# A change to a kernel

A Trainium2 kernel in raw Bass. Each change is traced through the code before it is run; then its result is given, and at the end why.

## The inputs

From the reference program:

~~~python
D_MODEL = 1024
BATCH = 1
SEQ = 2048
DEPTH = 1
HEAD_DIM = 64
ROPE_THETA = 10000.0
RMS_EPS = 1e-6
NEG_INF = -1e30
DIL_PAIRS = ((128, 1), (512, 4), (2048, 16))
DIL_HEADS = 4
DIL_TOTAL_HEADS = len(DIL_PAIRS) * DIL_HEADS
DIL_W = DIL_TOTAL_HEADS * HEAD_DIM
DIL_BLOCK = 64
SWA_Q_HEADS = 8
SWA_KV_HEADS = 2
SWA_WINDOW = 128
SWA_BLOCK = 128
SWA_QW = SWA_Q_HEADS * HEAD_DIM
SWA_KVW = SWA_KV_HEADS * HEAD_DIM
N_BRANCHES = 2
IN_SPLITS = tuple(int(v) for v in np.cumsum([DIL_W, DIL_W, DIL_W, SWA_QW, SWA_KVW, SWA_KVW, D_MODEL]))
IN_WIDTH = 3 * DIL_W + SWA_QW + 2 * SWA_KVW + N_BRANCHES * D_MODEL
MOE_GROUPS = 4
EXPERTS_PER_GROUP = 8
N_EXPERTS = MOE_GROUPS * EXPERTS_PER_GROUP
TOP_K = 2
D_EXPERT = 512
MOE_BLOCK = 128
N_MOD = 6
kernel_name = 'hybrid_dilated_swa_hmoe_adaln_encoder'
_drawn_inputs = setup_inputs
def setup_inputs(seed: int = 0) -> dict:
    key = jax.random.key(seed)
    ks = jax.random.split(key, 20)
    f32 = jnp.float32
    nrm = lambda k, shape, fan: jax.random.normal(k, shape, f32) * (fan ** -0.5)
    L, D = DEPTH, D_MODEL
    return {
        'x': jax.random.normal(ks[0], (BATCH, SEQ, D), f32),
        'c': jax.random.normal(ks[1], (BATCH, D), f32),
        'positions': jnp.broadcast_to(jnp.arange(SEQ, dtype=jnp.int32), (BATCH, SEQ)),
        'w_ada': nrm(ks[2], (L, D, N_MOD * D), D),
        'b_ada': 0.02 * jax.random.normal(ks[3], (L, N_MOD * D), f32),
        'g_mix': 1.0 + 0.05 * jax.random.normal(ks[4], (L, D), f32),
        'w_in': nrm(ks[5], (L, D, IN_WIDTH), D),
        'sink_logits': jax.random.normal(ks[6], (L, SWA_Q_HEADS), f32),
        'w_branch_a': nrm(ks[7], (L, DIL_HEADS * HEAD_DIM, D), DIL_HEADS * HEAD_DIM),
        'w_branch_b': nrm(ks[8], (L, SWA_QW, D), SWA_QW),
        'w_out': nrm(ks[9], (L, D, D), D),
        'g_ffn': 1.0 + 0.05 * jax.random.normal(ks[10], (L, D), f32),
        'w_group': nrm(ks[11], (L, D, MOE_GROUPS), D),
        'b_group': 0.01 * jax.random.normal(ks[12], (L, MOE_GROUPS), f32),
        'w_route': nrm(ks[13], (L, D, N_EXPERTS), D),
        'b_route': 0.01 * jax.random.normal(ks[14], (L, N_EXPERTS), f32),
        'w_expert_gate': nrm(ks[15], (L, N_EXPERTS, D, D_EXPERT), D),
        'w_expert_up': nrm(ks[16], (L, N_EXPERTS, D, D_EXPERT), D),
        'w_expert_down': nrm(ks[17], (L, N_EXPERTS, D_EXPERT, D), D_EXPERT),
        'g_final': 1.0 + 0.05 * jax.random.normal(ks[18], (D,), f32),
    }
def setup_inputs(seed=0):
    import zlib
    import numpy as np
    out = dict(_drawn_inputs(seed))
    spreads = {}
    factors = {'sink_logits': 8.0, 'b_group': 3.189, 'b_route': 3.824}
    for name, (base, spread) in spreads.items():
        noise = np.random.default_rng([zlib.crc32(name.encode()), seed]).standard_normal(out[name].shape)
        drawn = base * np.exp(spread * noise) if base else spread * noise
        out[name] = __import__('jax').numpy.asarray(drawn.astype(out[name].dtype))
    for name, factor in factors.items():
        out[name] = (out[name] * factor).astype(out[name].dtype)
    return out
~~~

## The kernel

This version passes the check below. Parts that the changes do not touch are left out, as marked.

~~~python
import numpy as np
import concourse.bass as bass
from concourse import mybir
from contextlib import ExitStack
F32 = mybir.dt.float32
F32R = mybir.dt.float32r
BF16 = mybir.dt.bfloat16
F16 = mybir.dt.float16
I32 = mybir.dt.int32
ALU = mybir.AluOpType
ACT = mybir.ActivationFunctionType
AX = mybir.AxisListType
ds = bass.ds
P = 128
# ... lines 15 to 18 left out
HD = 64
# ... lines 20 to 28 left out
E = 32
GROUPS = 4
# ... lines 31 to 34 left out
MAX_BLOCKS = SEQ * 2 // BLK + E
# ... lines 36 to 51 left out
XBUF = 3
# ... lines 53 to 58 left out
TILES_PER_GROUP = 2 * TT
PIECE = PASS_COLS // 2
SWA_T0 = 3 * TILES_PER_GROUP
STEPS = 4 * TILES_PER_GROUP
STAT = HD + 2
# ... lines 64 to 68 left out
def wait(eng, sem, n):
    if not (isinstance(n, int) and n <= 0):
        eng.wait_ge(sem, n)
class Chain:
    def __init__(self, eng, sem):
        self.eng, self.sem, self.n = eng, sem, 0
# ... lines 75 to 78 left out
    def join(self):
        wait(self.eng, self.sem, self.n)
# ... lines 81 to 90 left out
def body(nc, A, out, ctx):
# ... lines 92 to 111 left out
    ident = keep("ident", [P, P])
# ... lines 113 to 133 left out
    m2 = Plan(after_hT)
    w_raw = [m2(f"w_raw{c}", [P, PIECE]) for c in range(2)]
    w_hi_at = m2.at
    w_hi = m2("w_hi", [P, 2 * KD, PASS_COLS], F32R)
    first_pass_end = m2.at + KD * PASS_COLS * 4
    w_lo_at = m2.at
    w_lo = m2("w_lo", [P, 2 * KD, PASS_COLS], F32R)
    h_hi = [m2(f"h_hi{c}", [P, KD, P], F32R) for c in range(2)]
    h_lo = [m2(f"h_lo{c}", [P, KD, P], F32R) for c in range(2)]
    kT_dil = m2("kT_dil", [P, SEQ + 2 * HD])
    v_dil = m2("v_dil", [P, TT + 1, P])
    kT_swa_at = m2.at
    kT_swa = m2("kT_swa", [P, SEQ + 2 * P])
    v_swa = m2("v_swa", [P, TT + 2, HD])
    qk_raw = m2("qk_raw", [P, 320])
    qk_tmp = m2("qk_tmp", [P, 320])
    qk_rot = m2("qk_rot", [P, 320])
    qst = [m2(f"qst{c}", [P, 2, P]) for c in range(2)]
    e_sb = [m2(f"e_sb{u}", [P, 2, 384]) for u in range(2)]
    eT = m2("eT", [P, 2, 384])
    o_row = [[m2(f"o_row{c}{u}", [P, 2, STAT]) for u in range(2)] for c in range(2)]
# ... lines 155 to 164 stand in the diff
    late_gain = in_swa("late_gain", [1, CHUNK])
    m0 = Plan(first_pass_end)
    w_first = m0("w_first", [P, KD, PASS_COLS])
    wada = [m0(f"wada{r}", [P, KD // 2, CHUNK]) for r in range(WADA)]
    c_col = m0("c_col", [P, KD])
    bias_gain = m0("bias_gain", [P, 3 * KD])
    bias_col, gain_col = bias_gain[:, 0:2 * KD], bias_gain[:, 2 * KD:3 * KD]
# ... lines 172 to 255 left out
    both = ug("both", E, BF16)
# ... lines 257 to 309 left out
    bank = [ctx.enter_context(nc.psum_tensor(f"bank{i}", [P, 512], F32)) for i in range(3)]
    S_ps = ctx.enter_context(nc.psum_tensor("S_ps", [P, 2, 512], F32))
    E_ps = ctx.enter_context(nc.psum_tensor("E_ps", [P, 2, 512], F32))
    O_ps = ctx.enter_context(nc.psum_tensor("O_ps", [P, 512], F32))
    PS = [bank[0], bank[1], bank[2], S_ps[:, 0, :], S_ps[:, 1, :], E_ps[:, 0, :], E_ps[:, 1, :], O_ps]
    sems = {}
    def sem(name):
        if name not in sems:
            sems[name] = ctx.enter_context(nc.semaphore(name))
        return sems[name]
# ... lines 320 to 323 left out
    KEYS = (256, 256, P, 384)
# ... lines 325 to 338 left out
    def unit(g, T, u):
        return T if g < 3 else 2 * T - SWA_T0 + u
    def units(g):
        return (0,) if g < 3 else (0, 1)
# ... lines 343 to 355 left out
    Y_IN += [(f"o_out{c}1", 16 * (TILES_PER_GROUP // 2 + 1)) for c in range(2)]
    X1_IN = [(f"m_in{c}", 16 * (TT // 2 + 1)) for c in range(2)] + [(f"g_in{c}", 16 * (CHUNKS * KD + 1)) for c in range(2)]
    assert len(Y_IN) == TT
    def group_of(T):
        return min(max(T, 0) // TILES_PER_GROUP, 3)
# ... lines 361 to 367 left out
            return (T - after) // KD
        return None
    HALVES = (slice(0, KD // 2), slice(KD // 2, KD))
    def tile_src(g, T, ks):
        tok = first_token(g, tile_of(T))
        return hT[:, ks, ds(tok, P, step=dilation(g))]
    def schedule(eng, step):
# ... lines 375 to 382 stand in the diff
    MERGE_STEP = {1: 0, 2: 1, 4: 2, 5: 3}
    JOB_STEP = 2
    def job_of(q, tile, rows):
        m = max(m for m, job in enumerate(JOBS) if any(t == tile and r == rows for t, r, _ in job))
        return NJOBS * q + m + 1
    def job_bank(q, m):
        return (2, 3, 6, 7, 2, 3)[m] if q == 0 else 4 * (m % 2) + 2
    @block.sync
    def _(sp):
# ... lines 392 to 394 left out
        def ada_half(n):
            j, h = n // 2, n % 2
            wait(sp, sem("mod_added"), (KD // 2) * (n - WADA + 1))
            sp.dma_start(wada[n % WADA][:], wv[:, h * (KD // 2):(h + 1) * (KD // 2), j * CHUNK:(j + 1) * CHUNK]).then_inc(sem(f"slot_in{n % WADA}"), 16)
        def x_in_round(q):
            wait(sp, sem("xT_done"), KD * (q - XBUF + 1))
            sp.dma_start(x_round[q % XBUF][:], xv[:, ROUND * q:ROUND * (q + 1), :]).then_inc(sem(f"x_in{q % 2}"), 16)
        def late_in(m):
            wait(sp, sem("late_added"), m - 1)
            j, k = FIRST_MOD + m // KD, m % KD
            sp.dma_start(late_w[m % 2][:].rearrange("p (a n) -> p a n", a=1), wv[:, k:k + 1, j * CHUNK:(j + 1) * CHUNK]).then_inc(sem(f"late_in{m % 2}"), 16)
        def late_offsets_in(i):
            wait(sp, sem("late_rows"), i)
# ... lines 408 to 427 left out
        sp.dma_start(sink_bc[:], A["sink_logits"][0:1, :].broadcast_to([P, SWA_HEADS])).then_inc(sem("pos_in"), 16)
# ... lines 429 to 434 left out
        for h in range(2):
            rows = slice(h * (KD // 2), (h + 1) * (KD // 2))
# ... lines 437 to 442 left out
        def step(T, c, gs, loads):
            g = gs[4]
            if late_piece(T) is not None and T + 1 < LATE:
                late_in(T + 1)
            if late_piece(T) is not None and T % KD == KD // 2:
                late_offsets_in(T // KD)
            if late_due(T, 4) is not None:
                late_out(late_due(T, 4))
            if g is not None:
                S = T - 3
                s, t = (S // TT) % 2, tile_of(S)
                tok = first_token(g, t)
                for u in units(g):
                    sp.wait_ge(sem("o_done"), unit(g, S, u) + 1)
                    if g < 3:
                        d = dilation(g)
                        dst = o_dil[g:g + 1, ds(tok, P, step=d), ds(s * (2 * STAT), 2 * STAT)]
                        src = o_row[1 - c][u][:].rearrange("p h m -> p (h m)")
                        dst = dst.rearrange("a p m -> (a p) m")
                    else:
                        dst = o_swa[ds(tok, P), ds(s * 256 + u * 128, 128)].rearrange("p (h m) -> p h m", h=2)
                        src = o_row[1 - c][u][:, :, 0:HD]
                    sp.dma_start(dst, src).then_inc(sem(f"o_out{1 - c}{u}"), 16)
# ... lines 466 to 468 left out
        for c in range(2):
            sp.wait_ge(sem(f"o_out{c}0"), 16 * STEPS // 2)
            sp.wait_ge(sem(f"o_out{c}1"), 16 * TILES_PER_GROUP // 2)
        gv = A["w_gb"]
        def gate_piece(tile, j, last_use):
            wait(sp, sem("g_lo_ready"), last_use)
# ... lines 475 to 506 left out
        for k in range(KD):
            wait(sp, sem("wo_lo_ready"), k - 3)
# ... lines 509 to 513 left out
            if k == 3:
                sp.wait_ge(sem("rows_out"), 16 * LATE_CHUNKS)
                for n, (t, row) in enumerate(((gt1b, 2), (A2b, 4), (B2b, 3))):
                    sp.dma_start(t[:], rows_d[row:row + 1, :].broadcast_to([P, D])).then_inc(sem("rows_in"), 16)
# ... lines 518 to 539 left out
        sp.dma_start(r_bias[:], A["b_rt"][0:1, :].broadcast_to([P, GROUPS + E])).then_inc(sem("rows_in"), 16)
# ... lines 541 to 576 left out
        for t, row in ((gt2b, rows_d[5:6, :]), (gfb, A["g_final"].rearrange("(a n) -> a n", a=1))):
            sp.dma_start(t[:], row.broadcast_to([P, D])).then_inc(sem("rows_in"), 16)
# ... lines 579 to 591 left out
    def _(pool):
# ... lines 593 to 631 left out
        def scale_rows(q):
            pool.wait_ge(sem("rstd"), q + 1)
            for r in POOL_ROWS[q]:
                row = x_round[q % XBUF][:, r, :]
                nc.gpsimd.tensor_scalar(row, row, rstd1[:, ROUND * q + r:ROUND * q + r + 1], None, ALU.mult).then_inc(sem("xn_pool"), 1)
# ... lines 637 to 656 left out
        nc.gpsimd.memset(v_swa[:, TT + 1, :], 0.0).then_inc(sem("attn_consts"), 1)
# ... lines 658 to 696 left out
        total = pool.value_load(ends[0:1, E - 1:E], min_val=E, max_val=MAX_BLOCKS)
# ... lines 698 to 721 left out
        pool.wait_ge(sem("y_out"), 16 * total)
        pool.wait_ge(sem("xg_in"), 16 * (total + 2))
        pool.sem_inc(sem("experts_done"), 1)
        pool.wait_ge(sem("rows_in"), 112)
        for t in range(TT):
            if t not in LAST:
                pool.wait_ge(sem("normed"), t + 1)
                nc.gpsimd.tensor_tensor(yp[t][:, 0, :], yp[t][:, 0, :], gfb[:], ALU.mult).then_inc(sem("out_ready"), 1)
    @block.scalar
    def _(act):
        act.wait_ge(sem("c_in"), 16)
        nc.scalar.activation(c_sil[:], c_col[:], ACT.Silu).then_inc(sem("c_silu"), 1)
        def raise_tile(T, c, g):
            for ks in HALVES:
                nc.scalar.activation(h_hi[c][:, ks], tile_src(g, T, ks), ACT.Copy).then_inc(sem("h_hi_ready"), 1)
        def raise_piece(T, c):
# ... lines 738 to 741 left out
            nc.scalar.activation(w_hi[:, ds(k, 1), c * PIECE:(c + 1) * PIECE], raw, ACT.Copy).then_inc(sem("w_hi_ready"), 1)
        def squares(q):
            act.wait_ge(sem(f"x_in{q % 2}"), 16 * (q // 2 + 1))
            for r in range(ROUND):
                t = ROUND * q + r
                wait(act, sem("sumsq"), t)
                nc.scalar.activation(sq1[:], x_round[q % XBUF][:, r, :], ACT.Square, accum_out=ssq1[:, t:t + 1]).then_inc(sem("sumsq"), 1)
            act.wait_ge(sem("sumsq"), ROUND * (q + 1))
            at = slice(ROUND * q, ROUND * (q + 1))
            nc.scalar.activation(rms1[:, at], ssq1[:, at], ACT.Sqrt, bias=eps_col, scale=1.0 / D).then_inc(sem("rms"), 1)
        def scale_rows(q):
            act.wait_ge(sem("rstd"), q + 1)
            for r in range(ROUND):
                if r not in POOL_ROWS[q]:
                    row = x_round[q % XBUF][:, r, :]
                    nc.scalar.activation(row, row, ACT.Copy, scale=rstd1[:, ROUND * q + r:ROUND * q + r + 1]).then_inc(sem("xn_act"), 1)
# ... lines 758 to 762 left out
        def raise_first(i):
            act.wait_ge(sem(f"w_in{i // 2}"), 16)
            rows = slice(2 * i, 2 * i + 2)
            nc.scalar.activation(w_hi[:, rows, :], w_first[:, rows, :], ACT.Copy).then_inc(sem("w_hi_ready"), 4)
# ... lines 767 to 790 left out
        def take_projection(T, c, g):
            act.wait_ge(sem("proj_done"), T + 1)
            wait(act, sem("rot_done"), T)
            t = tile_of(T)
            src = bank[c]
            nq = 256 if g < 3 else 320
            nc.scalar.activation(qk_raw[:, 0:nq], src[:, 0:nq], ACT.Copy)
            if g == 2:
                last = nc.scalar.activation(v_dil[:, ds(t, 1), :], src[:, 256:384].rearrange("p (a m) -> p a m", a=1), ACT.Copy)
            elif g < 3:
                nc.scalar.activation(v_dil[HD:P, ds(t, 1), :], src[0:HD, 256:384].rearrange("p (a m) -> p a m", a=1), ACT.Copy)
                last = nc.scalar.activation(v_dil[0:HD, ds(t + 1, 1), :], src[HD:P, 256:384].rearrange("p (a m) -> p a m", a=1), ACT.Copy)
# ... lines 803 to 809 stand in the diff
                raise_piece(T, c)
            g2, g3 = gs[3], gs[4]
            def probs_T(u):
                n = unit(g3, T - 3, u)
                act.wait_ge(sem("eT_done"), n + 1)
                w = KEYS[g3]
                src = E_ps[:, 0, 0:2 * w] if g3 < 3 else E_ps[:, :, 0:384]
                if g3 < 3:
                    src = src.rearrange("p (h w) -> p h w", h=2)
                nc.scalar.activation(eT[:, :, 0:w], src, ACT.Copy).then_inc(sem("eT_ready"), 1)
            def exponentials(u):
                n = unit(g2, T - 2, u)
                act.wait_ge(sem("max_ready"), n + 1)
                w = KEYS[g2]
                row = o_row[c][u]
                for h in range(2):
                    last = nc.scalar.activation(e_sb[u][:, h, 0:w], e_sb[u][:, h, 0:w], ACT.Exp, bias=row[:, h, HD:HD + 1],
                                                scale=SCALE, accum_out=row[:, h, HD + 1:HD + 2])
                if g2 == 3:
                    last = nc.scalar.activation(esk[c][u][:], snk[c][u][:], ACT.Exp)
                last.then_inc(sem("exp_done"), 1)
# ... lines 831 to 836 stand in the diff
            if g2 is not None:
                for u in units(g2):
                    exponentials(u)
        schedule(act, step)
        def raise_gate(n, c):
            act.wait_ge(sem("gates_done"), n + 1)
            for j in range(2):
                act.wait_ge(sem(f"g_in{j}"), 16 * (n + 1))
                cols = slice(j * (GATE_COLS // 2), (j + 1) * (GATE_COLS // 2))
                nc.scalar.activation(g_hi[c][:, cols], g_raw[j][:], ACT.Copy).then_inc(sem("g_hi_ready"), 1)
        def raise_chunk(q, k, cc):
            nc.scalar.activation(x_hi[cc][:, ds(k, 1), :], hT[:, ds(k, 1), ds(q * CHUNK, CHUNK)], ACT.Copy).then_inc(sem("x_hi_ready"), 1)
        act.wait_ge(sem("o_done"), SWA_T0 + 2 * TILES_PER_GROUP)
# ... lines 850 to 852 left out
        def job_out(q, m):
# ... lines 854 to 861 left out
            nc.scalar.activation(dst, PS[job_bank(q, m)][:].rearrange("p (k s) -> p k s", k=dst.shape[1]), ACT.Copy).then_inc(sem("oT_ready"), 1)
        def raise_rows(q):
            act.wait_ge(sem("oT_ready"), NJOBS * (q + 1))
            act.wait_ge(sem("gates_done"), KD * q + 2)
            for b in range(3):
                nc.scalar.activation(o_hi[:, 2 * b:2 * b + 2, :], o_in[:, 2 * b:2 * b + 2, :], ACT.Copy).then_inc(sem("o_hi_ready"), 1)
# ... lines 868 to 904 left out
        def high_out(k):
            act.wait_ge(sem(f"slot_in{k % 4}"), 16 * (MOD_LOADS[k % 4] + k // 4 + 1))
            nc.scalar.activation(wo_hi[:, k, :], wo_raw[k % 4][:], ACT.Copy).then_inc(sem("wo_hi_ready"), 1)
        high_out(0)
        def high_tile(t, c, i):
            act.wait_ge(sem(f"m_in{c}"), 16 * (i + 1))
            wait(act, sem("y_done"), t - 1)
            nc.scalar.activation(m_hi[c][:], m_in[c][:], ACT.Copy).then_inc(sem("m_hi_ready"), 1)
# ... lines 913 to 944 left out
        def gate_up_high(e, k, slot, count):
            act.wait_ge(sem(f"ring_in{slot}"), count)
            nc.scalar.activation(gu[:, ds(gu_row(e, 0, k), 1), :], w_in[slot][:].rearrange("p (a n) -> p a n", a=1), ACT.Copy).then_inc(sem("gu_hi_ready"), 1)
        def next_expert_high(g, e, pieces):
            wait(act, sem("gu_done"), g)
            for j in pieces:
                gate_up_high(e + 1, j, j % RING, ring_count(e, j))
        def down_high(g, e, extra=0):
            wait(act, sem("down_done"), g)
            for k in range(KE):
                slot = (KD + k) % RING
                act.wait_ge(sem(f"ring_in{slot}"), ring_count(e, KD + k) - extra)
                nc.scalar.activation(dn_hi[:, k, :], w_in[slot][:], ACT.Copy).then_inc(sem("dn_hi_ready"), 1)
# ... lines 958 to 970 left out
        def block_head(g):
            act.wait_ge(sem("gu_done"), g + 1)
            wait(act, sem("hT_done"), g)
            nc.scalar.activation(hg[:], PS[0][:], ACT.Silu).then_inc(sem("silu_done"), 1)
            rows_T(g + 1)
        def block_tail(g):
# ... lines 977 to 979 left out
            nc.scalar.activation(h_hiT[:], PS[6][:].rearrange("p (k s) -> p k s", k=KE), ACT.Copy).then_inc(sem("hT_high"), 1)
# ... lines 981 to 985 left out
        total = act.value_load(ends[0:1, E - 1:E], min_val=E, max_val=MAX_BLOCKS)
# ... lines 987 to 1011 left out
        def weights_of(t):
            wait(act, sem("mixed"), t - MIXERS + 1)
# ... lines 1014 to 1021 left out
        def norm_rows(t):
            act.wait_ge(sem("rstd"), ROUNDS + TT + t + 1)
            nc.scalar.activation(yp[t][:, 0, :], yp[t][:, 0, :], ACT.Copy, scale=rstd3[:, t:t + 1]).then_inc(sem("normed"), 1)
# ... lines 1025 to 1034 left out
    def _(dve):
        ch = Chain(dve, sem("dve_chain"))
        link = lambda ins: (ch(ins), ch.join())
        def add_chunk(j):
            for k in range(KD):
# ... lines 1040 to 1042 left out
                wait(dve, sem("mod_added"), m)
                acc, w, by = mod_sum[j % 2][:], wada[n % WADA][:, k % (KD // 2), :], c_sil[:, k:k + 1]
                if k == 0:
                    wait(dve, sem("mod_mm"), j - 1)
# ... lines 1047 to 1056 left out
        def row_stats(q):
            dve.wait_ge(sem("rms"), q + 1)
            at = slice(ROUND * q, ROUND * (q + 1))
            nc.vector.reciprocal(rstd1[:, at], rms1[:, at]).then_inc(sem("rstd"), 1)
        def take_blocks(q):
            for k in range(0, KD, 2):
                dve.wait_ge(sem("xT_done"), KD * q + k + 1)
                nc.vector.tensor_scalar(hT[:, k, q * CHUNK:(q + 1) * CHUNK], turn_bank(KD * q + k), A1[:, k:k + 1], B1[:, k:k + 1], ALU.mult, ALU.add).then_inc(sem("h_all"), 1)
# ... lines 1065 to 1073 left out
        pf = pos_f[:].rearrange("p (t a) -> p t a", a=1).broadcast_to([P, 3 * TT, HALF])
        fr = invf[:].rearrange("p (a f) -> p a f", a=1).broadcast_to([P, 3 * TT, HALF])
        link(nc.vector.tensor_tensor(ang[:], pf, fr, ALU.mult))
        link(nc.vector.tensor_scalar(turn[:], ang[:], float(1 / (2 * np.pi)), MAGIC, ALU.mult, ALU.add))
        link(nc.vector.tensor_scalar(turn[:], turn[:], -MAGIC, None, ALU.add))
        for part in PI2:
            link(nc.vector.scalar_tensor_tensor(ang[:], turn[:], -part, ang[:], ALU.mult, ALU.add))
        dve.sem_inc(sem("turned"), 1)
        link(nc.vector.tensor_scalar(nsink[:], sink_bc[:], -1.0, None, ALU.mult))
# ... lines 1083 to 1097 left out
        def rotary(S, g):
            row = tile_of(S) + (0 if g == 3 else TT * g)
            nh = 4 if g < 3 else 5
            dve.wait_ge(sem("proj_evicted"), S + 1)
            wait(dve, sem("qkT_done"), S)
            cos_b = cos_t[:, ds(row, 1), :].broadcast_to([P, 2 * nh, HALF])
            sin_b = sin_t[:, ds(row, 1), :].broadcast_to([P, nh, HALF])
# ... lines 1105 to 1107 left out
            nc.vector.tensor_tensor(qk_rot[:, 0:nh * HD].rearrange("p (h m) -> p h m", m=HALF), raw.rearrange("p (h m) -> p h m", m=HALF), cos_b, ALU.mult)
            nc.vector.scalar_tensor_tensor(tmp4[:, :, 0:HALF], r4[:, :, HALF:HD], -1.0, sin_b, ALU.mult, ALU.mult)
            nc.vector.tensor_tensor(tmp4[:, :, HALF:HD], r4[:, :, 0:HALF], sin_b, ALU.mult).then_inc(sem("rot_parts"), 1)
            dve.wait_ge(sem("rot_parts"), S + 1)
            nc.vector.tensor_tensor(qk_rot[:, 0:nh * HD], qk_rot[:, 0:nh * HD], qk_tmp[:, 0:nh * HD], ALU.add).then_inc(sem("rot_done"), 1)
        def late_add(m):
            i, k = m // KD, m % KD
            dve.wait_ge(sem(f"late_in{m % 2}"), 16 * (m // 2 + 1))
            wait(dve, sem("late_added"), m)
            acc, w, by = late_sum[i % 2][:], late_w[m % 2][:], c_sil[:, k:k + 1]
            if k == 0:
                wait(dve, sem("late_mm"), i - 1)
                ins = nc.vector.tensor_scalar(acc, w, by, None, ALU.mult)
            else:
                ins = nc.vector.scalar_tensor_tensor(acc, w, by, acc, ALU.mult, ALU.add)
            ins.then_inc(sem("late_added"), 1)
        def late_take(i):
            j = FIRST_MOD + i
            dve.wait_ge(sem("late_mm"), i + 1)
            dve.wait_ge(sem("g_in"), 32 + 16 * (i + 1) + 16 * min(max(j - 7, 0), 2))
            wait(dve, sem("rows_out"), 16 * i)
            ins = nc.vector.tensor_tensor(late_row[:], PS[6][0:1, :], late_bias[:], ALU.add)
            if j // 2 == 4:
# ... lines 1131 to 1138 stand in the diff
                    rotary(S, g1)
                dve.wait_ge(sem("qkT_done"), S + 1)
                t = tile_of(S)
                q = qst[1 - c]
                tb = bank[2]
                for pair in range(1 if g1 < 3 else 2):
                    nc.vector.tensor_copy(q[:, pair, :], tb[:, pair * P:(pair + 1) * P])
# ... lines 1146 to 1151 left out
            if late_piece(T) is not None:
                late_add(T)
            if late_due(T, 3) is not None:
                late_take(late_due(T, 3))
            for u in (0, 1):
                if g2 is not None and u in units(g2):
                    S = T - 2
                    n = unit(g2, S, u)
                    dve.wait_ge(sem("s_done"), n + 1)
                    w = KEYS[g2]
                    e = e_sb[u][:, :, 0:w]
                    src, mk = S_ps[:, :, 0:w], mask_dil if g2 < 3 else mask_swa
                    keys = slice(HD, HD + w) if g2 == 2 else slice(0, w)
                    m = mk[:, ds(mask_index(g2, tile_of(S)), 1), keys].broadcast_to([P, 2, w])
                    nc.vector.tensor_tensor(e, src, m, ALU.add).then_inc(sem("masked"), 1)
                    if g2 == 3 and u == 1 and gs[1] is not None:
                        rotary(T, 3)
                    dve.wait_ge(sem("masked"), n + 1)
                    wait(dve, sem("max_ready"), n)
                    nc.vector.tensor_reduce(mx[:], e, AX.X, ALU.max).then_inc(sem("maxed"), 1)
                    dve.wait_ge(sem("maxed"), n + 1)
                    wait(dve, sem(f"o_out{c}{u}"), 8 * (S - c) if u == 0 else 8 * (S - c) - 8 * SWA_T0)
                    negm = o_row[c][u][:, :, HD:HD + 1].rearrange("p h a -> p (h a)")
                    if g2 < 3:
                        nc.vector.tensor_scalar(negm, mx[:], -SCALE, None, ALU.mult).then_inc(sem("max_ready"), 1)
                    else:
                        head = ((S // TT) % 2) * 4 + 2 * u
# ... lines 1179 to 1200 stand in the diff
        def lower_chunk(q, k, cc):
            dve.wait_ge(sem("x_hi_ready"), KD * q + k + 1)
            at = (slice(None), ds(k, 1), ds(q * CHUNK, CHUNK))
            nc.vector.tensor_tensor(hT_lo[at], hT[at], x_hi[cc][:, ds(k, 1), :].bitcast(F32), ALU.subtract).then_inc(sem("x_lo_ready"), 1)
        def merge_link(ins, n):
            ins.then_inc(sem("merge_step"), 1)
            dve.wait_ge(sem("merge_step"), n)
        def merge_tile(j):
# ... lines 1209 to 1211 left out
            den = rows[:, :, :, HD + 1:HD + 2].rearrange("p g h a -> p g (h a)")
            w = wg[j % 2]
            per_h = lambda t2: t2[:].rearrange("p (a h) -> p a h", a=1).broadcast_to([P, 3, DIL_HEADS])
# ... lines 1215 to 1219 left out
            merge_link(nc.vector.tensor_tensor(wden[:], w[:], den, ALU.mult), n + 3)
            merge_link(nc.vector.tensor_reduce(dsum[:], wden[:].rearrange("p g h -> p h g"), AX.X, ALU.add), n + 4)
            merge_link(nc.vector.reciprocal(dsum[:], dsum[:]), n + 5)
            merge_link(nc.vector.tensor_tensor(w[:], w[:], per_h(dsum), ALU.mult), n + 6)
            flat_w = w[:].rearrange("p g (h a) -> p (g h) a", a=1).broadcast_to([P, 3 * DIL_HEADS, HD])
            vals = rows.rearrange("p g h m -> p (g h) m")[:, :, 0:HD]
            merge_link(nc.vector.tensor_tensor(vals, vals, flat_w, ALU.mult), n + 7)
            part = lambda g: rows[:, g, :, 0:HD]
            merge_link(nc.vector.tensor_tensor(part(0), part(0), part(1), ALU.add), n + 8)
            nc.vector.tensor_tensor(oa[j % 2].rearrange("p (h m) -> p h m", m=HD), part(0), part(2), ALU.add).then_inc(sem("oa_ready"), 1)
        def lower_rows(q):
            for b in range(3):
                dve.wait_ge(sem("o_hi_ready"), 3 * q + b + 1)
                at = (slice(None), slice(2 * b, 2 * b + 2), slice(None))
# ... lines 1234 to 1240 left out
        for q in range(CHUNKS):
            more = q + 1 < CHUNKS
            for n in range(KD):
# ... lines 1244 to 1250 left out
                nc.vector.tensor_tensor(sig[:, 0, :], sig[:, 0, :], PS[4 * c + 2][:], ALU.mult)
                nc.vector.tensor_tensor(sig[:, 1, :], sig[:, 1, :], PS[4 * c + 3][:], ALU.mult).then_inc(sem("gated"), 1)
                dve.wait_ge(sem("gated"), N + 3)
                nc.vector.tensor_tensor(mg[c][:], sig[:, 0, :], sig[:, 1, :], ALU.add).then_inc(sem("merged"), 1)
# ... lines 1255 to 1260 left out
        def residual(t, c, i):
            dve.wait_ge(sem("y_done"), t + 1)
            wait(dve, sem(f"x1_out{c}"), 32 * i)
            for j in range(2):
                last = nc.vector.tensor_tensor(x1[c][:, j * 512:(j + 1) * 512], PS[2 * c + j][:], gt1b[:, j * 512:(j + 1) * 512], ALU.mult)
# ... lines 1266 to 1268 left out
            nc.vector.tensor_tensor(x1[c][:], x1[c][:], x_in[c][:], ALU.add).then_inc(sem("x1_ready"), 1)
            dve.wait_ge(sem("sumsq"), 1 * TT + t + 1)
            nc.vector.tensor_scalar(st2[:, 1:2], st2[:, 0:1], 1.0 / D, EPS, ALU.mult, ALU.add).then_inc(sem("meansq"), 1)
            dve.wait_ge(sem("rms"), ROUNDS + t + 1)
            nc.vector.reciprocal(st2[:, 3:4], st2[:, 2:3]).then_inc(sem("rstd"), 1)
            dve.wait_ge(sem("rstd"), ROUNDS + t + 1)
            nc.vector.scalar_tensor_tensor(h2[c][:], x1[c][:], st2[:, 3:4], A2b[:], ALU.mult, ALU.mult).then_inc(sem("h2_scaled"), 1)
            dve.wait_ge(sem("h2_scaled"), t + 1)
            nc.vector.tensor_tensor(h2[c][:], h2[c][:], B2b[:], ALU.add).then_inc(sem("h2_ready"), 1)
# ... lines 1278 to 1291 left out
        rb = r_bias[:].rearrange("p (a n) -> p a n", a=1).broadcast_to([P, TT, GROUPS + E])
# ... lines 1293 to 1313 left out
        nc.vector.tensor_tensor(both[:], oh[0][:], oh[1][:], ALU.add).then_inc(sem("both_ready"), 1)
# ... lines 1315 to 1351 left out
        for k in range(2):
# ... lines 1353 to 1355 left out
            nc.vector.tensor_tensor(lane_oh[k][:], wide_rows(iota_r, P), lane_f[:, :, k:k + 1].broadcast_to([P, TT, P]), ALU.is_equal).then_inc(sem("oh_ready"), 1)
# ... lines 1357 to 1381 left out
        def block_head(g):
            dve.wait_ge(sem("silu_done"), g + 1)
            nc.vector.tensor_tensor(hg[:], hg[:], PS[1][:], ALU.mult).then_inc(sem("h_ready"), 1)
# ... lines 1385 to 1391 left out
        total = dve.value_load(ends[0:1, E - 1:E], min_val=E, max_val=MAX_BLOCKS)
# ... lines 1393 to 1413 left out
        def add_residual(t):
            dve.wait_ge(sem("mixed"), t + 1)
            row = yp[t][:, 0, :]
            for j in range(2):
                half = slice(j * 512, (j + 1) * 512)
                last = nc.vector.tensor_tensor(yp[t][:, 0, half], PS[2 * (t % MIXERS) + j][:], gt2b[:, half], ALU.mult)
# ... lines 1420 to 1422 left out
            nc.vector.tensor_tensor(row, row, xl[:, t, :], ALU.add).then_inc(sem("acc_ready"), 1)
        def finish(t):
            dve.wait_ge(sem("rms"), ROUNDS + TT + t + 1)
            nc.vector.reciprocal(rstd3[:, t:t + 1], rms3[:, t:t + 1]).then_inc(sem("rstd"), 1)
            if t in LAST:
                dve.wait_ge(sem("normed"), t + 1)
                nc.vector.tensor_tensor(yp[t][:, 0, :], yp[t][:, 0, :], gfb[:], ALU.mult).then_inc(sem("last_ready"), 1)
# ... lines 1430 to 1436 left out
    def _(pe):
# ... lines 1438 to 1444 left out
        def turn_blocks(q, ks):
            pe.wait_ge(sem("xn_pool"), sum(len(rows) for rows in POOL_ROWS[:q + 1]))
            pe.wait_ge(sem("xn_act"), sum(ROUND - len(rows) for rows in POOL_ROWS[:q + 1]))
            for k in ks:
# ... lines 1449 to 1451 left out
                for r in range(ROUND):
                    last = nc.tensor.transpose(turn_bank(n)[:, r * P:(r + 1) * P], x_round[q % XBUF][:, r, k * P:(k + 1) * P], ident[:])
                last.then_inc(sem("xT_done"), 1)
        pe.wait_ge(sem("g_in"), 32)
        nc.tensor.transpose(bank[2][:, 2 * TT:2 * TT + 3 * KD], vec_rows[:], ident[0:3 * KD, 0:3 * KD])
        pe.wait_ge(sem("pos_cast"), 2)
        nc.tensor.transpose(bank[2][:, 0:TT], pos_rows[:], ident[0:TT, 0:TT])
        by_r = pos_4[:].rearrange("b (i r) -> b r i", r=4)
        for r in range(4):
            last = nc.tensor.transpose(bank[2][:, TT + 4 * r:TT + 4 * r + 4], by_r[:, r, :], ident[0:4, 0:4])
# ... lines 1462 to 1468 left out
            turn_blocks(q, range(KD))
        pe.wait_ge(sem("h_all"), TT)
        pe.wait_ge(sem("h_all_act"), TT)
        def project(T, c, g, ks):
            row = ((T // TT) % 2) * KD
            for k in ks:
                for a, (x, w) in enumerate(((h_hi, w_hi), (h_hi, w_lo), (h_lo, w_hi))):
# ... lines 1476 to 1481 stand in the diff
                pe.wait_ge(sem("h_lo_ready"), 2 * T + 1)
                pe.wait_ge(sem("w_lo_ready"), TT * (T // TT) + TT)
                wait(pe, sem("proj_evicted"), T - 1)
                project(T, c, g, (0, 1, 2, 3))
            if late_due(T, 2) is not None:
                i = late_due(T, 2)
# ... lines 1488 to 1493 stand in the diff
                if g1 < 3:
                    nc.tensor.transpose(tb[:, 0:P], qk_rot[:, 0:P], ident[:])
                    last = nc.tensor.transpose(tb[:, P:2 * P], qk_rot[:, P:2 * P], ident[:])
                else:
                    nc.tensor.transpose(tb[:, 0:P], qk_rot[:, 0:P], ident[:])
                    nc.tensor.transpose(tb[:, P:2 * P], qk_rot[:, P:2 * P], ident[:])
                    last = nc.tensor.transpose(tb[0:HD, 2 * P:3 * P], qk_rot[:, 2 * P:2 * P + HD], ident[:])
                last.then_inc(sem("qkT_done"), 1)
            if g is not None:
                pe.wait_ge(sem("h_lo_ready"), 2 * T + 2)
                project(T, c, g, (4, 5))
            two = (g2 == 3 or g3 == 3)
            for u in (0, 1):
                if g3 is not None and u in units(g3):
                    n = unit(g3, T - 3, u)
                    pe.wait_ge(sem("exp_done"), n + 1)
                    for h in range(2):
                        nj = KEYS[g3] // P
                        for j in range(nj):
# ... lines 1513 to 1518 stand in the diff
                    if isinstance(T, int) and T - 1 >= STEPS:
                        pe.wait_ge(sem("qk_ready"), STEPS)
                    else:
                        pe.wait_ge(sem("qk_ready"), T)
                    wait(pe, sem("masked"), n)
                    t, w = tile_of(S), KEYS[g2]
                    for h in range(2):
                        at = slice(h * HD, (h + 1) * HD)
                        if g2 < 3:
                            last = nc.tensor.matmul(S_ps[:, h, 0:w], qst[c][at, 0, :], kT_dil[at, ds(t * P + (HD if g2 == 2 else 0), w)], start=True, stop=True)
                        else:
                            last = nc.tensor.matmul(S_ps[:, h, 0:w], qst[c][at, u, :], kT_swa[at, ds(t * P, w)], start=True, stop=True)
                    last.then_inc(sem("s_done"), 1)
                if g is not None:
                    if u == 0:
                        project(T, c, g, (6,) if two else (6, 7))
                    elif two:
                        project(T, c, g, (7,))
                if g3 is not None and u in units(g3):
# ... lines 1538 to 1551 stand in the diff
        parts = lambda w, x: ((w[0], x[0]), (w[0], x[1]), (w[1], x[0]))
        def job(q, m):
            for i, (tile, rows, k) in enumerate(JOBS[m]):
                j = TILES * q + tile
                if rows == "a":
                    pe.wait_ge(sem("oa_ready"), j + 1)
                else:
                    pe.wait_ge(sem(f"od_in{j % 2}"), 32 * (j // 2 + 1))
                src = oa[j % 2] if rows == "a" else ob[j % 2]
                last = nc.tensor.transpose(PS[job_bank(q, m)][:, i * P:(i + 1) * P], src[:, k * P:(k + 1) * P], ident[:])
# ... lines 1562 to 1616 left out
        def turn_tile(t, c):
            pe.wait_ge(sem("h2_ready"), t + 1)
            wait(pe, sem("h2T_ready"), t)
            for k in range(KD):
                last = nc.tensor.transpose(PS[4 + k // 4][:, (k % 4) * P:(k % 4 + 1) * P], h2[c][:, k * P:(k + 1) * P], ident[:])
            last.then_inc(sem("h2T_done"), 1)
        def route_tile(t):
            pe.wait_ge(sem("h2T_ready"), t + 1)
            wait(pe, sem("logits_ready"), t)
# ... lines 1626 to 1661 left out
        total = pe.value_load(ends[0:1, E - 1:E], min_val=E, max_val=MAX_BLOCKS)
        def turn_rows(g):
            pe.wait_ge(sem("xg_in"), 16 * (g + 1))
            wait(pe, sem("xT_ready"), g)
# ... lines 1666 to 1668 left out
        def gate_up(g, e):
            pe.wait_ge(sem("xT_ready"), g + 1)
            wait(pe, sem("h_ready"), g)
# ... lines 1672 to 1712 left out
        for t in range(TT):
            pe.wait_ge(sem("mixers"), t + 1)
            pe.wait_ge(sem(Y_IN[t][0]), Y_IN[t][1])
            wait(pe, sem("gated_rows"), t - MIXERS + 1)
# ... lines 1717 to 1753 left out
~~~

## The check

Each version is built for the chip and then run in the instruction-level simulator with its race detector on. The run must end, and the outputs must be finite and agree with the reference within bounds. A version can fail by a data race, a semaphore race, a deadlock, NaN or inf, wrong values, a read of memory that it has not written, or a refusal by the build. The simulator fills memory that was never written with NaN and refuses most reads of bytes that still belong to an earlier tile. The race detector takes semaphore waits and drains, with what follows from them, as order. Queue order serves between TensorE's matmuls and transposes, except in the row-tile case below; on another engine it does not order a compute instruction's write after an earlier compute instruction's read, whatever the distance. It also counts as data races, when nothing orders them, two engines on one PSUM bank and 32-partition quadrant, reads included; two matmuls from different row tiles of one tiling mode into one bank and quadrant; and two Pool instructions in which different Q7 cores both read or both write the same 16 partitions, the cores being counted from each operand's start partition. A wait on an engine's compute instruction covers its earlier compute instructions. Most reads of SBUF or PSUM bytes last written under another tensor's name are refused, padding included.

## Change 1, to the kernel above

~~~diff
--- before.py
+++ after.py
@@ -155,10 +155,11 @@
     mx = m2("mx", [P, 2])
     snk = [[m2(f"snk{c}{u}", [P, 2]) for u in range(2)] for c in range(2)]
     esk = [[m2(f"esk{c}{u}", [P, 2]) for u in range(2)] for c in range(2)]
-    rden = m2("rden", [P, 2])
+    rden = [m2(f"rden{u}", [P, 2]) for u in range(2)]
     late_w = [m2(f"late_w{c}", [P, CHUNK]) for c in range(2)]
     late_sum = [m2(f"late_sum{c}", [P, CHUNK]) for c in range(2)]
     late_row = m2("late_row", [1, CHUNK])
+    o_turn = m2("o_turn", [P, P])
     assert m2.at <= top_start, (m2.at, top_start)
     in_swa = Plan(kT_swa_at + P * 4)
     late_bias = in_swa("late_bias", [1, CHUNK])
@@ -375,8 +376,11 @@
         def straight(T):
             gs = [group_of(x) if 0 <= x < STEPS else None for x in (T + 1, T, T - 1, T - 2, T - 3)]
             step(T, T % 2, gs, T < STEPS - TT)
-        for T in range(STEPS + 3):
+        for T in range(STEPS + 4):
             straight(T)
+    O_COLS = slice(384, 512)
+    def second_pair(T):
+        return unit(3, T - 4, 1) if 3 * TILES_PER_GROUP <= T - 4 < STEPS else None
     JOBS = ([(0, "b", k) for k in range(4)], [(u, "a", k) for k in range(2) for u in range(2)], [(1, "b", k) for k in range(4)],
             [(2, "b", k) for k in range(4)], [(u, "a", k) for k in range(2) for u in (2, 3)], [(3, "b", k) for k in range(4)])
     assert len(JOBS) == NJOBS
@@ -803,7 +807,13 @@
             else:
                 last = nc.scalar.activation(v_swa[:, ds(t + 1, 1), :], src[:, 320:384].rearrange("p (a m) -> p a m", a=1), ACT.Copy)
             last.then_inc(sem("proj_evicted"), 1)
+        def take_turned(n):
+            act.wait_ge(sem("pv_done"), n + 1)
+            wait(act, sem("o_turned"), n - SWA_T0)
+            nc.scalar.activation(o_turn[:], O_ps[:, 0:P], ACT.Copy).then_inc(sem("o_taken"), 1)
         def step(T, c, gs, loads):
+            if second_pair(T) is not None:
+                take_turned(second_pair(T))
             if gs[0] is not None:
                 raise_tile(T + 1, 1 - c, gs[0])
             if loads and not (isinstance(T, int) and T + TT >= PASSES * TT):
@@ -831,6 +841,7 @@
             if g3 is not None:
                 probs_T(0)
             if g3 == 3:
+                take_turned(unit(3, T - 3, 0))
                 probs_T(1)
             if gs[1] is not None:
                 take_projection(T, c, gs[1])
@@ -1131,8 +1142,21 @@
                 link(ins)
                 ins = nc.vector.scalar_tensor_tensor(late_row[:], late_row[:], 1.0, late_gain[:], ALU.add, ALU.mult)
             ins.then_inc(sem("late_rows"), 1)
+        def share(n, u, row, esk_u):
+            total = rden[u]
+            den = row[:, :, HD + 1:HD + 2].rearrange("p h a -> p (h a)")
+            nc.vector.tensor_tensor(total[:], den, esk_u[:], ALU.add).then_inc(sem("den_step"), 1)
+            dve.wait_ge(sem("den_step"), 2 * (n - SWA_T0) + 1)
+            nc.vector.reciprocal(total[:], total[:]).then_inc(sem("den_step"), 1)
+            dve.wait_ge(sem("den_step"), 2 * (n - SWA_T0) + 2)
+            rb = total[:].rearrange("p (h a) -> p h a", a=1).broadcast_to([P, 2, HD])
+            dve.wait_ge(sem("o_turned"), n - SWA_T0 + 1)
+            src = S_ps[:, 0, O_COLS].rearrange("p (h m) -> p h m", h=2)
+            nc.vector.tensor_tensor(row[:, :, 0:HD], src, rb, ALU.mult).then_inc(sem("o_done"), 1)
         def step(T, c, gs, loads):
             g1, g2, g3 = gs[2], gs[3], gs[4]
+            if second_pair(T) is not None:
+                share(second_pair(T), 1, o_row[c][1], esk[c][1])
             if g1 is not None:
                 S = T - 1
                 if g1 < 3:
@@ -1179,22 +1203,13 @@
                         nc.vector.scalar_tensor_tensor(negm, mx[:], -SCALE, nsink[:, ds(head, 2)], ALU.mult, ALU.min).then_inc(sem("nm_step"), 1)
                         dve.wait_ge(sem("nm_step"), n - SWA_T0 + 1)
                         nc.vector.tensor_tensor(snk[c][u][:], negm, sink_bc[:, ds(head, 2)], ALU.add).then_inc(sem("max_ready"), 1)
-                if g3 is not None and u in units(g3):
-                    S = T - 3
-                    n = unit(g3, S, u)
-                    row = o_row[1 - c][u]
+                if g3 is not None and g3 < 3 and u == 0:
+                    n = unit(g3, T - 3, u)
                     dve.wait_ge(sem("pv_done"), n + 1)
                     src = O_ps[:, 0:P].rearrange("p (h m) -> p h m", h=2)
-                    if g3 < 3:
-                        nc.vector.tensor_copy(row[:, :, 0:HD], src).then_inc(sem("o_done"), 1)
-                    else:
-                        den = row[:, :, HD + 1:HD + 2].rearrange("p h a -> p (h a)")
-                        nc.vector.tensor_tensor(rden[:], den, esk[1 - c][u][:], ALU.add).then_inc(sem("den_step"), 1)
-                        dve.wait_ge(sem("den_step"), 2 * (n - SWA_T0) + 1)
-                        nc.vector.reciprocal(rden[:], rden[:]).then_inc(sem("den_step"), 1)
-                        dve.wait_ge(sem("den_step"), 2 * (n - SWA_T0) + 2)
-                        rb = rden[:].rearrange("p (h a) -> p h a", a=1).broadcast_to([P, 2, HD])
-                        nc.vector.tensor_tensor(row[:, :, 0:HD], src, rb, ALU.mult).then_inc(sem("o_done"), 1)
+                    nc.vector.tensor_copy(o_row[1 - c][u][:, :, 0:HD], src).then_inc(sem("o_done"), 1)
+                if g3 == 3 and u == 1:
+                    share(unit(3, T - 3, 0), 0, o_row[1 - c][0], esk[1 - c][0])
             if gs[1] == 3 and g2 != 3:
                 rotary(T, 3)
         schedule(dve, step)
@@ -1476,6 +1491,11 @@
                     last = nc.tensor.matmul(bank[c][:, 0:PASS_COLS].rearrange("p (a m) -> p a m", a=1), x[c][:, k, :], w[:, ds(row + k, 1), :], start=(k == 0 and a == 0), stop=(k == KD - 1 and a == 2))
             if ks[-1] == KD - 1:
                 last.then_inc(sem("proj_done"), 1)
+        def turn_output(n, scores):
+            pe.wait_ge(sem("o_taken"), n - SWA_T0 + 1)
+            pe.wait_ge(sem("masked"), scores)
+            pe.wait_ge(sem("o_done"), n)
+            nc.tensor.transpose(S_ps[:, 0, O_COLS], o_turn[:], ident[:]).then_inc(sem("o_turned"), 1)
         def step(T, c, gs, loads):
             g, g1, g2, g3 = gs[1], gs[2], gs[3], gs[4]
             if g is not None:
@@ -1488,6 +1508,8 @@
                 pe.wait_ge(sem("late_added"), KD * (i + 1))
                 wait(pe, sem("late_rows"), i)
                 nc.tensor.matmul(PS[6][0:1, :], ones_col, late_sum[i % 2][:], start=True, stop=True).then_inc(sem("late_mm"), 1)
+            if second_pair(T) is not None:
+                turn_output(second_pair(T), unit(3, min(T - 3, STEPS - 1), 1) + 1)
             if g1 is not None:
                 pe.wait_ge(sem("rot_done"), T)
                 tb = bank[2]
@@ -1513,6 +1535,8 @@
                             dst = E_ps[:, 0, (nj * h + j) * P:(nj * h + j + 1) * P] if g3 < 3 else E_ps[:, h, j * P:(j + 1) * P]
                             last = nc.tensor.transpose(dst, e_sb[u][:, h, j * P:(j + 1) * P], ident[:])
                     last.then_inc(sem("eT_done"), 1)
+                if g3 == 3 and u == 1:
+                    turn_output(unit(3, T - 3, 0), unit(3, min(T - 2, STEPS - 1), int(g2 is None)) + 1)
                 if g2 is not None and u in units(g2):
                     S = T - 2
                     n = unit(g2, S, u)
@@ -1538,14 +1562,23 @@
                     S = T - 3
                     n = unit(g3, S, u)
                     pe.wait_ge(sem("eT_ready"), n + 1)
-                    wait(pe, sem("o_done"), n)
                     t = tile_of(S)
                     nj = KEYS[g3] // P
-                    for h in range(2):
+                    if g3 < 3:
+                        wait(pe, sem("o_done"), n)
+                        for h in range(2):
+                            for j in range(nj):
+                                v = v_dil[:, ds(t + j, 1), h * HD:(h + 1) * HD]
+                                last = nc.tensor.matmul(O_ps[:, h * HD:(h + 1) * HD].rearrange("p (a m) -> p a m", a=1), eT[:, h, j * P:(j + 1) * P], v,
+                                                        start=(j == 0), stop=(j == nj - 1))
+                    else:
+                        if n == SWA_T0:
+                            pe.wait_ge(sem("o_done"), n)
+                        wait(pe, sem("o_taken"), n - SWA_T0)
                         for j in range(nj):
-                            v = v_dil[:, ds(t + j, 1), h * HD:(h + 1) * HD] if g3 < 3 else v_swa[:, ds(t + j, 1), :]
-                            last = nc.tensor.matmul(O_ps[:, h * HD:(h + 1) * HD].rearrange("p (a m) -> p a m", a=1), eT[:, h, j * P:(j + 1) * P], v,
-                                                    start=(j == 0), stop=(j == nj - 1))
+                            for h in range(2):
+                                last = nc.tensor.matmul(O_ps[h * HD:(h + 1) * HD, 0:P], v_swa[:, t + j, :], eT[:, h, j * P:(j + 1) * P],
+                                                        start=(j == 0), stop=(j == nj - 1))
                     last.then_inc(sem("pv_done"), 1)
         schedule(pe, step)
         pe.sem_inc(sem("gates_done"), 2)
~~~

### Trace

1. The hunks, in order.
- Plan: `rden` becomes two [P, 2] tiles; new `o_turn` [P, P], fp32, 512 B per partition.
- `schedule`: one more trip, T up to STEPS+3; `O_COLS` = 384:512; `second_pair(T)` names unit u=1 of tile T-4.
- ACT: `take_turned(n)` copies `O_ps[:, 0:P]` to `o_turn`; semaphores `pv_done`, `o_turned`, `o_taken`.
- DVE: `share` reads `S_ps[:, 0, O_COLS]`, writes `o_row`, increments `den_step` and `o_done`; u=0 of tile T-3 is shared in the u=1 trip, u=1 a step later.
- PE: `turn_output` transposes `o_turn` into `S_ps[:, 0, O_COLS]`; the SWA PV matmul swaps operands and writes `O_ps[h*HD:(h+1)*HD, 0:P]`.
- SP: the code is unchanged; its waits and DMAs now meet a later `o_done`.

2. Numbers. TT = 16, TILES_PER_GROUP = 32, SWA_T0 = 96, STEPS = 128. `unit(3,S,u)` = 2S-96+u, so tile 96 gives 96 and 97, tile 127 gives 158 and 159. Write a = unit(3,T-3,0); then the second pair is a-1, the scores of T-2 are a+2 and a+3. Space grows by about 0.5 KiB; `top_start` is left out, so the total cannot be formed.

3. The new PV matmul. lhsT `v_swa[:, t+j, :]` is [128, 64], rhs `eT` is [128, 128], output 64 partitions by 128 columns, starting at partition 0 or 64. The two groups interleave in one bank, each with `start=(j == 0)`. Does the second start clear the first group's bits? The Trainium skill, "PSUM — Partial Sum Buffer", states that a first matmul clears the bank only on the quadrants it writes. h=0 writes quadrants 0-1, h=1 quadrants 2-3, so both sums survive. Both use all 128 rows, so they are column tiles, not row tiles. After the transpose, columns are h*64+d, which matches `"p (h m) -> p h m"`.

4. `O_ps` and `o_turn`. PV(n) waits `o_taken` >= n-96, the copy of unit n-1; for n=96 it waits `o_done` >= 96, the last dilated DVE copy. `take_turned(n)` waits `pv_done` >= n+1 and `o_turned` >= n-96, so the previous transpose has read `o_turn`. The first write of `o_turn` (n=96, T=99) comes before its first read through `o_taken` >= 1. Both buffers are closed.

5. Progress in a middle step, T=110, a=118. ACT: take(117) needs PV(117) from step 109. PE: turn(117) needs `o_taken` >= 22, `masked` >= unit(3,107,1)+1 = 120, `o_done` >= 117, all from step 109 or the take just named. DVE share(117) follows. PE: PV(118) needs `o_taken` >= 22; ACT take(118); PE turn(118) needs `masked` >= unit(3,108,0)+1 = 121, which DVE's u=0 trip gives after scores(120), and `o_done` >= 118 from share(117). No cycle. Last trips: T=130 has g2 None, turn(158) waits `masked` >= 160, the full count; T=131 turns and shares 159, `o_done` reaches 160, as `raise` later expects with `SWA_T0 + 2 * TILES_PER_GROUP`. SP at step T waits `o_done` >= unit(S,1)+1, given at the head of DVE step T+1, before DVE's `o_out{c}1` wait there. That resolves.

6. Buffer parity. share(u=1) at step T uses `o_row[c][1]` for tile T-4; tile S was written at step S+2 with c = S%2, and (T-4)%2 = T%2. Correct row. DVE rewrites `negm` in that row for tile T-2 after `o_out{c}1` >= 8(S-c)-768; at S=98 that is 16, the DMA of unit 97, which waited on `o_done`. `esk[c][1]` is rewritten by ACT after `max_ready`, a later DVE instruction. `rden[u]` is rewritten two units on, after `o_turned` waits that follow `o_done` of the earlier unit. The reads of `den` and `esk` in `share` lost the `pv_done` wait; for u=0 at T=110 they need exp(118) from step 109. DVE has waited `o_turned` >= 22 in share(117) and `s_done` of 120, and PE issued scores(120) after waiting `exp_done` >= 119. Covered. For share(119) at step 111: DVE waited `s_done` of 121, after PE's `exp_done` >= 120. Covered as well.

7. The bank of `S_ps[:, 0, :]`. Scores for h=0 write columns 0:384 of this bank, the turned output sits at 384:512 of the same 2 KiB bank, all 128 partitions. The same skill page states that two engines on one bank and quadrant collide even at disjoint columns, and the check counts it as a race. So every PE write must be ordered against every DVE read of the bank.
- turn(n) against the masked read: closed by `pe.wait_ge(sem("masked"), scores)`.
- turn(n) against share(n-1): closed by `pe.wait_ge(sem("o_done"), n)`.
- Are the score matmuls ordered after `share` reads the bank? First case, T=99, u=1 trip. PE issues turn(96), then at once scores of unit(3,97,1) = 99, with waits `qk_ready` >= 99 and `wait(pe, sem("masked"), n)` = 99. `masked` >= 99 is the masked add of unit 98, in DVE's u=0 trip, already required by turn(96). DVE's u=1 trip runs `dve.wait_ge(sem("s_done"), 100)` first and `share(96)` last. So scores(99) finish before share(96) reads. The next PE write is turn(97), after `o_done` >= 97. This case closes. The start flag of the scores clears bits only, so the turned data stays.

8. The second case, u=1 units. Step 100: PE turn(97), then DVE share(97) at the head of its step. The next PE write to the bank is scores(100) in the u=0 trip, waiting `qk_ready` >= 100 and `masked` >= 100. `masked` >= 100 is from step 99, too early. `qk_ready` is incremented in the g1 block, S = T-1 = 99, which follows `share` in DVE's step; the increment line is left out (lines 1146 to 1151), but PE step T waiting for count T means tiles 0..T-1, and tile T-1 is copied at DVE step T. A wait on that instruction covers share(97). Closed while g1 exists, T <= 128.

9. The tail. T=129: g1 is None, g2 = 3 (tile 127). PE: `T - 1 >= STEPS`, so it waits `qk_ready` >= 128, given at DVE step 128. second_pair(129) = unit(3,125,1) = 155. PE issues turn(155), waits `exp_done` >= 157 for transposes of unit 156, then scores(158) after `masked` >= 158, the add of unit 157 in step 128. `exp_done` >= 157 comes from ACT step 128 (exp of tile 126), which rests on DVE step 128. No `rot_done` wait occurs, as g1 is None. DVE step 129 opens with share(155): it waits `o_turned` >= 60 and reads `S_ps[:, 0, 384:512]`. PE writes `S_ps[:, 0, 0:384]` with no wait on `o_done` >= 156, and DVE's `s_done` >= 159 wait comes after the share. Neither access is ordered before the other: a PE write and a DVE read on one bank and all four quadrants.

10. Remaining tail. T=130 and 131 have no score matmuls; turns wait `o_done`. ACT leaves the loop through `o_done` >= 160; later PE use of PS[3] lies partly in lines left out.

11. Weighing. Values, counts and progress hold on the printed lines. The one open fault is step 9: at T=129 the score matmul of unit 158 and the share of unit 155 meet in bank `S_ps[:, 0]` with no semaphore between them, independent of schedule. A space refusal is possible but unsupported. The forecast is a data race by PSUM bank conflict.

Verdict before the run: it fails with a data race (chance of passing: 7 in 100).

### Result

The version failed with a data race.

~~~text
PsumBankConflict: PSUM bank conflict (core 0): DVE READ(S_ps) and the earlier PE WRITE(S_ps) both use PSUM bank 3, partitions 0-31, and nothing orders them: the earlier instruction is PE instruction #5261 and engine DVE is only synchronized with PE instructions through #5254.
Prior Instruction I-17756 :  PE Matmult wait:S[masked]>=158 out=[dt.float32@S_ps_set:[[1024, 128], [1, 384]]] in=[dt.float32@sb_kT_swa_74_set+1920:[[2304, 64], [1, 384]], dt.float32@sb_qst1_80_set:[[256, 64], [1, 128]]] start_tensor_calc=True stop_tensor_calc=True tile_size=(64, 128) tile_position=(0, 0) 
Current Instruction I-9468 : DVE TensorTensor wait:S[o_turned]>=60 out=[dt.float32@sb_o_row11_87_set:[[132, 128], [66, 2], [1, 64]]] in=[dt.float32@S_ps_set+384:[[1024, 128], [1, 128]], dt.float32@sb_rden1_98_set:[[2, 128], [1, 2], [0, 64]]] op=AluOpType.mult  update:S[o_done]++1
~~~

## Trying a fix

Step 9 found it: PE #5261 is the h=0 score matmul of unit 158 at T=129 (`masked` >= 158); the DVE read is `share(155)` (`o_turned` >= 60). The tail branch's `qk_ready` >= 128 predates that share; PE needs `o_done` >= 156 there.

~~~diff
--- before.py
+++ after.py
@@ -1543,4 +1543,5 @@
                     if isinstance(T, int) and T - 1 >= STEPS:
                         pe.wait_ge(sem("qk_ready"), STEPS)
+                        pe.wait_ge(sem("o_done"), unit(3, T - 4, 1) + 1)
                     else:
                         pe.wait_ge(sem("qk_ready"), T)
~~~

At T=129 the added wait is for 155 + 1 = 156, given by `share(155)`, so scores(158) follow its bank read. That share needs only turn(155), which PE issues earlier in the step, so no cycle forms. The u=1 trip already waits for 156 in turn(156), and T=130 and 131 have no scores. The remaining risk is a fault after the loop in left-out lines, such as reuse of `o_turn` space; passing is likely. Chance of passing: 85 in 100.

The patched version passed the check.

The run confirms the wait for `o_done` >= 156 and the tail's progress in the simulator; the patched version was not run on a chip. It cures the fault by ordering the write after the read. The u=1 repeat adds nothing, since turn(156) waits for the same count. That `qk_ready` "predates that share" rests on a left-out increment.

## Why change 1 failed

The rule, in the check and in the Trainium skill, "PSUM — Partial Sum Buffer": two engines on one bank and quadrant need an order, even at disjoint columns. In the passing kernel DVE's only printed read of this bank in the loop was the masked add, covered by `wait(pe, sem("masked"), n)`. A chip would be harmed where the two overlap: the skill page gives `PSUM_COLLISION` and wrong data for the reader.

The trace in hindsight. The trace's forecast was right, and step 9 decided it.

Step 5's count of 160 is right, but its "as `raise` later expects" names the wrong place: the wait on `SWA_T0 + 2 * TILES_PER_GROUP` stands after `raise_chunk`'s definition in ACT's body, in no `raise` function.

Step 8 rested on the left-out `qk_ready` increment; no conflict was reported before T=129, which agrees with it. The build settles step 2's space doubt; the patched version's pass settles, for the simulator, step 10's later use of `PS[3]`.

To carry over. When a change puts a second result into spare columns of a PSUM bank that TensorE keeps writing, check each TensorE write against each other engine's read or write of that bank in the same quadrants. Do so separately for the tail trips, where a stage that supplied the order indirectly has stopped.
